# A change to a kernel

A Trainium2 kernel in Tile. Each change is traced through the code before it is run; then its result is given, and at the end why.

## The inputs

From the reference program:

~~~python
D_MODEL = 1024
BATCH = 1
SEQ = 1024
DEPTH = 2
N_A_LAYERS = DEPTH // 2
N_B_LAYERS = DEPTH - N_A_LAYERS
HG_HEADS = 8
HG_DIM = D_MODEL // HG_HEADS
HG_CHUNK = 32
SW_Q_HEADS = 16
SW_KV_HEADS = 4
SW_HEAD_DIM = D_MODEL // SW_Q_HEADS
SW_GROUP = SW_Q_HEADS // SW_KV_HEADS
SW_WINDOW = 128
REL_BUCKETS = 32
REL_MAX_DIST = 128
FFN_DIM = 2816
CONV_WIDTH = 3
ALPHA = (2.0 * DEPTH) ** 0.25
BETA = (8.0 * DEPTH) ** -0.25
LN_EPS = 1e-5
RMS_EPS = 1e-6
kernel_name = "yoco_hgrn2_swa_sink_convffn"
_drawn_inputs = setup_inputs
def setup_inputs(seed: int = 0) -> dict:
    key = jax.random.key(seed)
    ks = jax.random.split(key, 24)
    D, F = D_MODEL, FFN_DIM
    kv_dim = SW_KV_HEADS * SW_HEAD_DIM
    nrm = jax.random.normal
    x = nrm(ks[0], (BATCH, SEQ, D), jnp.float32)
    hgrn_w_in = nrm(ks[1], (N_A_LAYERS, D, 4 * D), jnp.float32) * D ** -0.5
    hgrn_w_in = hgrn_w_in.at[..., 2 * D:3 * D].multiply(BETA)
    hgrn_lb_logits = nrm(ks[2], (N_A_LAYERS + 1, D), jnp.float32) * 0.5
    hgrn_gnorm_w = 1.0 + 0.02 * nrm(ks[3], (N_A_LAYERS, HG_DIM), jnp.float32)
    hgrn_w_out = nrm(ks[4], (N_A_LAYERS, D, D), jnp.float32) * D ** -0.5 * BETA
    swa_w_q = nrm(ks[5], (N_B_LAYERS, D, D), jnp.float32) * D ** -0.5
    swa_sinks = nrm(ks[6], (N_B_LAYERS, SW_Q_HEADS), jnp.float32) * 0.5
    swa_w_out = nrm(ks[7], (N_B_LAYERS, D, D), jnp.float32) * D ** -0.5 * BETA
    shared_w_kv = nrm(ks[8], (D, 2 * kv_dim), jnp.float32) * D ** -0.5
    shared_w_kv = shared_w_kv.at[:, kv_dim:].multiply(BETA)
    rel_bias = nrm(ks[9], (REL_BUCKETS, SW_Q_HEADS), jnp.float32) * 0.5
    ffn_w_in = nrm(ks[10], (DEPTH, D, 2 * F), jnp.float32) * D ** -0.5 * BETA
    ffn_conv_w = nrm(ks[11], (DEPTH, CONV_WIDTH, 2 * F), jnp.float32) * CONV_WIDTH ** -0.5
    ffn_conv_b = nrm(ks[12], (DEPTH, 2 * F), jnp.float32) * 0.02
    ffn_w_out = nrm(ks[13], (DEPTH, F, D), jnp.float32) * F ** -0.5 * BETA
    ln_mix_g = 1.0 + 0.02 * nrm(ks[14], (DEPTH, D), jnp.float32)
    ln_mix_b = 0.02 * nrm(ks[15], (DEPTH, D), jnp.float32)
    ln_ffn_g = 1.0 + 0.02 * nrm(ks[16], (DEPTH, D), jnp.float32)
    ln_ffn_b = 0.02 * nrm(ks[17], (DEPTH, D), jnp.float32)
    return {"x": x, "hgrn_w_in": hgrn_w_in, "hgrn_lb_logits": hgrn_lb_logits,
            "hgrn_gnorm_w": hgrn_gnorm_w, "hgrn_w_out": hgrn_w_out,
            "swa_w_q": swa_w_q, "swa_sinks": swa_sinks, "swa_w_out": swa_w_out,
            "shared_w_kv": shared_w_kv, "rel_bias": rel_bias,
            "ffn_w_in": ffn_w_in, "ffn_conv_w": ffn_conv_w, "ffn_conv_b": ffn_conv_b,
            "ffn_w_out": ffn_w_out, "ln_mix_g": ln_mix_g, "ln_mix_b": ln_mix_b,
            "ln_ffn_g": ln_ffn_g, "ln_ffn_b": ln_ffn_b}
def setup_inputs(seed=0):
    import zlib
    import numpy as np
    out = dict(_drawn_inputs(seed))
    spreads = {}
    factors = {'hgrn_lb_logits': 4.483,
     'hgrn_gnorm_w': 25.717,
     'swa_sinks': 37.944,
     'rel_bias': 4.733,
     'ffn_conv_b': 8.0}
    for name, (base, spread) in spreads.items():
        noise = np.random.default_rng([zlib.crc32(name.encode()), seed]).standard_normal(out[name].shape)
        drawn = base * np.exp(spread * noise) if base else spread * noise
        out[name] = __import__('jax').numpy.asarray(drawn.astype(out[name].dtype))
    for name, factor in factors.items():
        out[name] = (out[name] * factor).astype(out[name].dtype)
    return out
~~~

## The kernel

This version passes the check below. Parts that the changes do not touch are left out, as marked.

~~~python
from contextlib import ExitStack
import numpy as np
import concourse.bass as bass
import concourse.tile as tile
from concourse import mybir
from concourse._compat import with_exitstack
from concourse.masks import make_identity
F32 = mybir.dt.float32
F32R = mybir.dt.float32r
U8 = mybir.dt.uint8
AF = mybir.ActivationFunctionType
ALU = mybir.AluOpType
P = 128
S = 1024
D = 1024
NB = S // P
KC = D // P
NH = 8
FF = 2816
NF = FF // P
ALPHA = float(4.0 ** 0.25)
LN_EPS = 1e-5
RMS_EPS = 1e-6
NEG = -3.0e38
BUCKETS = (list(range(16)) + [16] * 3 + [17] * 2 + [18] * 3 + [19] * 3 + [20] * 4 + [21] * 4
           + [22] * 5 + [23] * 6 + [24] * 6 + [25] * 7 + [26] * 8 + [27] * 10 + [28] * 10
           + [29] * 12 + [30] * 14 + [31] * 15)
def constant_arrays():
# ... lines 29 to 31 left out
    masks[:, 0] = s == t
    pair = lambda m: (s // (2 * m) == t // (2 * m)) & (s % (2 * m) < m) & (t % (2 * m) >= m)
    masks[:, 1] = pair(1)
    for j in range(2):
        masks[:, 2 + j] = pair(2) & (s % 4 == j)
    for i in range(2, 5):
        masks[:, 2 + i] = pair(1 << i)
    masks[:, 7] = t > s
    tri = np.zeros((P, 2, P), np.float32)
    tri[:, 0] = s <= t
    tri[:, 1] = s > t
    onehot = np.zeros((32, 2 * P), np.float32)
    for x in range(2 * P - 1):
        onehot[BUCKETS[(P - 1 - x) % P], x] = 1.0
    return {"masks": masks, "tri": tri, "onehot": onehot}
YA, YB, YC, YD = 5.0, 3.0, 2.2, 8.0
LEAD = [0, 3, 2, 2, 2, 2, 1, 1]
class Order:
    def __init__(self):
        self.t = 0.0
        self.chains = []
    def spawn(self, gen, delay=0.0):
        task = [self.t + delay, gen]
        self.chains.append(task)
        return task
    def step(self, task):
        try:
            wait = next(task[1])
            task[0] = self.t + wait
        except StopIteration:
            task[1] = None
            self.chains.remove(task)
    def tick(self):
        for task in sorted(self.chains, key=lambda k: k[0]):
            if task[0] <= self.t:
                self.step(task)
    def finish(self, tasks):
        for task in tasks:
            while task[1] is not None:
                self.step(task)
@with_exitstack
def trunk(ctx: ExitStack, tc: tile.TileContext, a: dict, out: bass.AP):
    nc = tc.nc
    PS = bass.MemoryType.PSUM
    od = Order()
    EN = mybir.EngineType
    cp = ctx.enter_context(tc.tile_pool(name="cp", bufs=1))
    rawp = ctx.enter_context(tc.tile_pool(name="rawp", bufs=3))
    hlp = ctx.enter_context(tc.tile_pool(name="hlp", bufs=6))
    sm = ctx.enter_context(tc.tile_pool(name="sm", bufs=2))
    mmp = ctx.enter_context(tc.tile_pool(name="mmp", bufs=4, space=PS))
    axp = ctx.enter_context(tc.tile_pool(name="axp", bufs=2, space=PS))
    drp = ctx.enter_context(tc.tile_pool(name="drp", bufs=1, space=bass.MemoryType.DRAM))
    T = cp.tile([P, NB, 2, KC, P], F32R, name="T")
    Y = cp.tile([P, 8, D], F32, name="Y")
    ident = cp.tile([P, P], F32, name="ident")
    nhalf = cp.tile([P, 1], F32, name="nhalf")
    par = cp.tile([P, 81], F32, name="par")
    cwt = cp.tile([P, 2, 4, 2 * NF], F32, name="cwt")
    lbt = cp.tile([P, 2, NH], F32, name="lbt")
    msk = cp.tile([P, 8, P], U8, name="msk")
    ones = cp.tile([P, P], F32R, name="ones")
    h2d = drp.tile([P, 8, D], F32, name="h2d")
    rbd = drp.tile([16, P, 2 * P], F32, name="rbd")
    def psmm():
        return mmp.tile([P, 512], F32, name="psmm")
    def psax():
        return axp.tile([P, 1024], F32, name="psax")
    def load(loads):
        raw = rawp.tile([P, 1024], F32, name="raw")
        for view, src in loads(raw):
            nc.sync.dma_start(view, src)
        return raw
    def unit(loads, eng=None):
        return split_raw(load(loads), eng)
    def split_raw(raw, eng=None):
        hl = hlp.tile([P, 2, 1024], F32R, name="hl")
        nc.scalar.copy(hl[:, 0, :], raw)
        (eng or nc.vector).tensor_tensor(hl[:, 1, :], raw, hl[:, 0, :].bitcast(F32), op=ALU.subtract)
        return hl
    def col_unit(w, c0, eng=None):
        wv = w.rearrange("(kc p) c -> p kc c", p=P)
        hl = unit(lambda r: [(r.rearrange("p (k c) -> p k c", k=KC), wv[:, :, c0:c0 + P])], eng)
        return hl.rearrange("p h (k c) -> p h k c", k=KC)
    def mm3(ps, st, mv, start, stop, n=512):
        nc.tensor.matmul(ps, st(0), mv(0), start=start, stop=False)
        nc.tensor.matmul(ps, st(0), mv(1), start=False, stop=False)
        nc.tensor.matmul(ps, st(1), mv(0), start=False, stop=stop)
        od.t += 3 * n / 2365.0
    def mm32(ps, lhsT, rhs, start=True, stop=True, cost=0.218, **kw):
        nc.tensor.matmul(ps, lhsT, rhs, start=start, stop=stop, **kw)
        od.t += cost
    def tr(ps, src):
        nc.tensor.transpose(ps, src, ident)
        od.t += 0.109
    def proj_T(hl, half, ps):
        v = ps.rearrange("p (a b) -> p a b", a=4)
        for kc in range(KC):
            mm3(v, lambda i: hl[:, i, kc, :], lambda i: T[:, 4 * half:4 * half + 4, i, kc, :],
                kc == 0, kc == KC - 1)
            od.tick()
    def proj_tok(us, tp, ps):
        for i in range(2):
            for kc in range(KC):
                mm3(ps[:, i * 256:(i + 1) * 256], lambda j: T[:, 2 * tp + i, j, kc, :],
                    lambda j: us[kc // 4][:, j, kc % 4, :], kc == 0, kc == KC - 1, n=256)
                od.tick()
    def split(hi, lo, src, eng=None):
        nc.scalar.copy(hi, src)
        return (eng or nc.vector).tensor_tensor(lo, src, hi.bitcast(F32), op=ALU.subtract)
    def split_scaled(hi, lo, src, scale):
        nc.scalar.activation(hi, src, AF.Copy, scale=scale)
        nc.vector.scalar_tensor_tensor(lo, src, scale, hi.bitcast(F32), op0=ALU.mult, op1=ALU.subtract)
    def ln_stats(y):
        st = sm.tile([P, 2, 6], F32, name="st")
        mv = sm.tile([P, 2], F32, name="mv")
        rs = sm.tile([P, 1], F32, name="rs")
        for i in range(2):
            nc.vector.bn_stats(st[:, i, :], y[:, i * 512:(i + 1) * 512])
        nc.vector.bn_aggr(mv, st)
        nc.vector.tensor_scalar(rs, mv[:, 1:2], 1.0, LN_EPS, op0=ALU.mult, op1=ALU.add)
        nc.gpsimd.tensor_tensor(rs, rs, nhalf, op=ALU.pow)
        return mv, rs
    hf_pool = [None, None]
    def ln_mid(tb, gcol, bcol):
        y = Y[:, tb, :]
        mv, rs = ln_stats(y)
        nc.vector.tensor_scalar(y, y, mv[:, 0:1], rs, op0=ALU.subtract, op1=ALU.mult)
        yield 9.0
        hf = hf_pool[0].tile([P, KC, P], F32, name=hf_pool[1], bufs=hf_pool[2])
        for q in range(2):
            ps = psmm()
            for k in range(4):
                tr(ps[:, k * P:(k + 1) * P], y[:, (4 * q + k) * P:(4 * q + k + 1) * P])
            for k in range(4):
                kc = 4 * q + k
                nc.scalar.activation(hf[:, kc, :], ps[:, k * P:(k + 1) * P], AF.Identity,
                                     bias=par[:, bcol + kc:bcol + kc + 1], scale=par[:, gcol + kc:gcol + kc + 1])
        split(T[:, tb, 0], T[:, tb, 1], hf)
    def ln_rows(rows, wait, spill=None):
        for tb in range(NB):
            for h in range(2):
                y = Y[:, tb, h * 512:(h + 1) * 512]
                nc.vector.tensor_tensor(y, y, rows[0][h], op=ALU.mult)
                nc.gpsimd.tensor_tensor(y, y, rows[1][h], op=ALU.add)
            if spill is not None:
                nc.sync.dma_start(spill[:, tb, :], Y[:, tb, :])
            yield wait
    def ln_last(tb, rows):
        y = Y[:, tb, :]
        mv, rs = ln_stats(y)
        if tb < NB - 1:
            nc.vector.scalar_tensor_tensor(y, y, mv[:, 0:1], rows[0], op0=ALU.subtract, op1=ALU.mult)
            nc.scalar.activation(y, y, AF.Copy, scale=rs)
            nc.gpsimd.tensor_tensor(y, y, rows[1], op=ALU.add)
            nc.sync.dma_start(out[0, tb * P:(tb + 1) * P, :], y)
        else:
            for h in range(2):
                hs = slice(h * 512, (h + 1) * 512)
                nc.vector.scalar_tensor_tensor(y[:, hs], y[:, hs], mv[:, 0:1], rows[0][:, hs],
                                               op0=ALU.subtract, op1=ALU.mult)
            for h in range(2):
                hs = slice(h * 512, (h + 1) * 512)
                nc.vector.scalar_tensor_tensor(y[:, hs], y[:, hs], rs, rows[1][:, hs], op0=ALU.mult, op1=ALU.add)
                nc.sync.dma_start(out[0, tb * P:(tb + 1) * P, hs], y[:, hs])
    def row_tiles(tiles, g, b):
        for r, v in zip(tiles, (g, b)):
            nc.sync.dma_start(r, bass.AP(tensor=v.tensor, offset=v.offset, ap=[[0, P], [1, D]]))
        return tiles
    def Y_to_T(h0, h1, t0, t1, eng=None):
        dst = T[:, t0:t1, :, h0:h1, :].rearrange("p t s k c -> p s k t c")
        split(dst[:, 0], dst[:, 1], Y[:, h0:h1, t0 * P:t1 * P].rearrange("p k (t c) -> p k t c", c=P), eng)
    def out_unit(rows, dh, u, eng=None):
        hl = unit(lambda r: [(r.rearrange("p (k c) -> p k c", k=2)[p0:p0 + n, k, :],
                              src[:, dh * 512:(dh + 1) * 512])
                             for k in range(2) for p0, n, src in rows(2 * u + k)], eng)
        return hl.rearrange("p h (k c) -> p h k c", k=2)
    def out_units(rows, dh):
        return [out_unit(rows, dh, u) for u in range(4)]
    def out_part(ps, us, tb, kcs):
        for kc in kcs:
            mm3(ps, lambda j: T[:, tb, j, kc, :], lambda j: us[kc // 2][:, j, kc % 2, :], kc == 0, kc == KC - 1)
            od.tick()
    def out_proj(us, begun, rows, resid, pool, ln):
        tasks = []
        for dh in range(2):
            if dh:
                us = out_units(rows, 1)
            for tb in range(NB):
                if dh == 0 and tb < len(begun):
                    ps = begun[tb]
                    out_part(ps, us, tb, range(KC - 1, KC))
                else:
                    ps = psmm()
                    out_part(ps, us, tb, range(KC))
                rt = pool.tile([P, 512], F32, name="c0", bufs=3)
                nc.sync.dma_start(rt, resid(tb, dh))
                nc.vector.scalar_tensor_tensor(Y[:, tb, dh * 512:(dh + 1) * 512], rt, ALPHA, ps,
                                               op0=ALU.mult, op1=ALU.add)
                if dh == 1:
                    tasks.append(od.spawn(ln(tb)))
                    od.tick()
        return tasks
    GROUPS = [[0, 1, 2], [3, 4, 5], [6, 7, 8], [9, 10, 11], [12, 13, 14], [15, 16, 17], [18, 19, 20, 21]]
    def ffn(l, ready, after_ready, rows_src, ln, fp):
        w_in, w_out = a["ffn_w_in"][l], a["ffn_w_out"][l]
        gts, wos, tasks = {}, {}, []
        def up(fc, first):
# ... lines 240 to 244 left out
            for part, half in order:
                if first and part == 0:
                    od.finish(ready[4 * half:4 * half + 4])
                    if half:
                        after_ready()
                proj_T(hls[part], half, pss[part][:, half * 512:(half + 1) * 512])
                if half == 0:
                    continue
                ci, ps = cis[part], pss[part]
                c = fp.tile([P, S], F32, name=f"c{part}", bufs=3 - part)
# ... lines 255 to 264 left out
            g = fp.tile([P, 2, S], F32R, name="g", bufs=4)
# ... lines 266 to 268 left out
        def down(gi):
            first, last = gi == 0, gi == len(GROUPS) - 1
            fcs = GROUPS[gi]
            def part(ps, tb, dh, ns):
                for n in ns:
                    mm3(ps, lambda j: gts[fcs[n]][:, j, tb * P:(tb + 1) * P],
                        lambda j: wos[fcs[n]][:, j, dh * 512:(dh + 1) * 512], n == 0, n == len(fcs) - 1)
                    od.tick()
# ... lines 277 to 308 left out
        rows = rows_src and row_tiles(pair(fp), *rows_src)
# ... lines 310 to 314 left out
    hgrn_pool = tc.tile_pool(name="hp", bufs=1, reuse_waits="tile")
    with hgrn_pool as hp:
        def ig_load(h, u):
            return load(lambda r: [(r.rearrange("p (k g c) -> p k g c", k=4, g=2)[:, :, g, :],
                                    w_iv[:, 4 * u:4 * u + 4, (2 + g) * D + h * P:(2 + g) * D + (h + 1) * P])
                                   for g in range(2)])
        def ig_split(raw, eng=None):
            return split_raw(raw, eng).rearrange("p h (k c) -> p h k c", k=4)
        VG = {}
        def ig_block(h, us, tp):
            if tp == 0:
                VG[h] = (hp.tile([P, NB, P], F32, name="V"), hp.tile([P, NB, P], F32, name="G"))
            V, G = VG[h]
            ps = psmm()
            proj_tok(us, tp, ps)
            pv = ps.rearrange("p (t g c) -> p t g c", t=2, g=2)
            ts = slice(2 * tp, 2 * tp + 2)
            nc.scalar.copy(V[:, ts, :], pv[:, :, 0, :])
            nc.scalar.activation(G[:, ts, :], pv[:, :, 1, :], AF.Sigmoid)
            nc.vector.tensor_tensor(G[:, ts, :], G[:, ts, :], pv[:, :, 1, :], op=ALU.mult)
        nc.gpsimd.memset(nhalf, -0.5)
        make_identity(nc, ident)
        one = hp.tile([P, P], F32, name="one")
        nc.gpsimd.memset(one, 1.0)
        nc.gpsimd.tensor_copy(ones, one)
        A = hp.tile([P, NB, P], F32, name="A")
        nc.gpsimd.memset(A, 0.0)
        with tc.tile_pool(name="ep", bufs=1, reuse_waits="tile") as ep:
            pr = ep.tile([81, P], F32, name="pr")
            def x_load(tb):
                nc.sync.dma_start(Y[:, tb, :], x[tb * P:(tb + 1) * P, :])
            def x_block(tb):
                ps = psax()
                for kc in range(KC):
                    tr(ps[:, kc * P:(kc + 1) * P], Y[:, tb, kc * P:(kc + 1) * P])
                split(T[:, tb, 0], T[:, tb, 1], ps.rearrange("p (k t) -> p k t", k=KC))
            def x_pair(tb):
                yield 0.0
                x_block(tb)
                yield 0.5
                x_block(tb + 1)
            warm = sm.tile([P, 1], F32, name="warm")
# ... lines 357 to 380 left out
            mf = hp.tile([P, 8, P], F32, name="kd")
# ... lines 382 to 386 left out
            lm = ep.tile([P, NH], F32, name="lm")
            le = ep.tile([P, 2, NH], F32, name="le")
# ... lines 389 to 397 left out
        def conv_params():
            yield 30.0
            for l in range(2):
                for k in range(2):
                    cr = hp.tile([88, P], F32, name="cr", bufs=2)
# ... lines 403 to 411 left out
            rb = hp.tile([32, 16], F32, name="rb")
            nc.scalar.dma_start(rb, a["rel_bias"])
            oh = hp.tile([32, 2 * P], F32, name="oh")
# ... lines 415 to 418 left out
            rl = hp.tile([16, 2 * P], F32, name="rl")
# ... lines 420 to 422 left out
        def qf(h):
            qs = hp.tile([P, S], F32, name="qs")
            fg = hp.tile([P, S], F32, name="fg")
            kp = hp.tile([P, S], F32, name="kp")
            hq = col_unit(w_in, h * P)
            hf = col_unit(w_in, D + h * P)
            for half in range(2):
                ts = slice(half * 512, (half + 1) * 512)
                ps = psmm()
                proj_T(hf, half, ps)
                nc.scalar.activation(fg[:, ts], ps, AF.Sigmoid)
                nc.vector.tensor_scalar(fg[:, ts], fg[:, ts], lbt[:, 1, h:h + 1], lbt[:, 0, h:h + 1],
                                        op0=ALU.mult, op1=ALU.add)
                nc.vector.tensor_scalar(kp[:, ts], fg[:, ts], -1.0, 1.0, op0=ALU.mult, op1=ALU.add)
                ps = psmm()
                proj_T(hq, half, ps)
                nc.scalar.activation(qs[:, ts], ps, AF.Sigmoid)
                nc.vector.tensor_tensor(qs[:, ts], qs[:, ts], ps, op=ALU.mult)
            return qs, fg, kp
        def recur(h, qs, fg, kp):
            qp = hp.tile([P, S], F32, name="qp")
            tot = hp.tile([P, S], F32, name="tot")
            def products(raw, name):
                hl = hp.tile([P, 2, raw.shape[1]], F32R, name=name)
                split(hl[:, 0, :], hl[:, 1, :], raw)
                return hl
            def column_sums(hl):
                ps = psax()
                n = hl.shape[2] // 512
                for j in range(n):
                    for k in range(2):
                        mm32(ps[:, j * 512:(j + 1) * 512], ones, hl[:, k, j * 512:(j + 1) * 512], k == 0, k == 1, 0.217)
                return ps
            def place(dst, mask, src):
                nc.vector.copy_predicated(dst, mask.unsqueeze(1).to_broadcast(list(dst.shape)), src)
            def scores(mi):
                ps = psax()
                for c in range(NB):
                    cs = slice(c * P, (c + 1) * P)
                    mm32(ps[:, cs], kp[:, cs], qp[:, cs])
                return lambda: place(A, msk[:, mi, :], ps.rearrange("p (c t) -> p c t", c=NB))
            level = [fg, 0]
            def update(i):
                m = 1 << i
                nb = S // (2 * m)
                Tm, off = level
                qv = qp.rearrange("p (b u m) -> p b u m", u=2, m=m)
                kv = kp.rearrange("p (b u m) -> p b u m", u=2, m=m)
                tv = Tm[:, off:off + 2 * nb].rearrange("p (b u) -> p b u", u=2)
                nc.vector.tensor_tensor(qv[:, :, 1, :], qv[:, :, 1, :],
                                        tv[:, :, 0:1].to_broadcast([P, nb, m]), op=ALU.mult)
                nc.gpsimd.tensor_tensor(kv[:, :, 0, :], kv[:, :, 0, :],
                                        tv[:, :, 1:2].to_broadcast([P, nb, m]), op=ALU.mult)
                noff = 0 if i == 0 else off + 2 * nb
                nc.vector.tensor_tensor(tot[:, noff:noff + nb], tv[:, :, 0], tv[:, :, 1], op=ALU.mult)
                level[:] = tot, noff
            yield 0.0
            r0 = hp.tile([P, S], F32, name="St")
            nc.gpsimd.tensor_tensor(r0, qs, kp, op=ALU.mult)
            p0 = products(r0, "p0")
            nc.vector.tensor_tensor(qp, qs, fg, op=ALU.mult)
            r1 = hp.tile([P, S // 2], F32, name="kd")
            nc.vector.tensor_tensor(r1, kp[:, 0::2], qp[:, 1::2], op=ALU.mult)
            p1 = products(r1, "p1")
            update(0)
            r2 = hp.tile([P, 2, S // 4, 2], F32, name="og")
            for j in range(2):
                nc.vector.tensor_tensor(r2[:, j], kp[:, j::4].unsqueeze(2).to_broadcast([P, S // 4, 2]),
                                        qp.rearrange("p (b u) -> p b u", u=4)[:, :, 2:], op=ALU.mult)
            yield YA
            ps = column_sums(p0)
            place(A, msk[:, 0, :], ps.rearrange("p (c t) -> p c t", c=NB))
            ps = column_sums(p1)
            place(A[:, :, 1::2], msk[:, 1, 1::2], ps[:, :512].rearrange("p (c t) -> p c t", c=NB))
            p2 = products(r2.rearrange("p j b u -> p (j b u)"), "p0")
            update(1)
            yield YB
            ps = column_sums(p2)
            for j in range(2):
                dst = A.rearrange("p c (b u) -> p c b u", u=4)[:, :, :, 2:]
                mv = msk[:, 2 + j, :].rearrange("p (b u) -> p b u", u=4)[:, :, 2:]
                place(dst, mv, ps[:, j * 512:(j + 1) * 512].rearrange("p (c b u) -> p c b u", c=NB, u=2))
            for i in range(2, 7):
                m = 1 << i
                if i < 5:
                    put = scores(2 + i)
                else:
                    ps = psax()
                    pv = ps.rearrange("p (c t) -> p c t", c=NB)
                    for c in range(NB):
                        for b in range(P // (2 * m)):
# ... lines 514 to 518 left out
                    def put():
                        for b in range(P // (2 * m)):
                            o = 2 * m * b
                            nc.scalar.copy(A[o:o + m, :, o + m:o + 2 * m], pv[o:o + m, :, o + m:o + 2 * m])
                update(i)
                put()
                yield YC
            off = level[1]
            ps = psax()
            for c in range(NB):
                cs = slice(c * P, (c + 1) * P)
                tr(ps[:, cs], kp[:, cs])
            kd = hp.tile([P, S], F32, name="kd")
            nc.scalar.copy(kd, ps)
            yield 2.2
            V, G = VG[h]
            ps = psax()
            for c in range(NB - 1):
                cs = slice(c * P, (c + 1) * P)
                mm32(ps[:, cs], kd[:, cs], V[:, c, :])
            St = hp.tile([P, NB, P], F32, name="St")
            for c in range(NB - 1):
# ... lines 541 to 543 left out
                else:
                    nc.vector.scalar_tensor_tensor(St[:, c + 1, :], St[:, c, :], tot[:, off + c:off + c + 1], pc,
                                                   op0=ALU.mult, op1=ALU.add)
            yield 2.6
            ps = psax()
            for c in range(NB):
                cs = slice(c * P, (c + 1) * P)
                mm32(ps[:, cs], A[:, c, :], V[:, c, :], stop=c == 0)
                if c:
                    mm32(ps[:, cs], qp[:, cs], St[:, c, :], start=False)
            og = hp.tile([P, NB, P], F32, name="og")
            ss = sm.tile([P, NB], F32, name="ss")
            pv = ps.rearrange("p (c t) -> p c t", c=NB)
            for c in range(NB):
                nc.scalar.activation(og[:, c, :], pv[:, c, :], AF.Square, accum_out=ss[:, c:c + 1])
            nc.gpsimd.tensor_scalar(ss, ss, 1.0 / P, RMS_EPS, op0=ALU.mult, op1=ALU.add)
            nc.gpsimd.tensor_tensor(ss, ss, nhalf.to_broadcast([P, NB]), op=ALU.pow)
            nc.vector.tensor_tensor(og, pv, G, op=ALU.mult)
            nc.vector.tensor_tensor(og, og, ss.unsqueeze(2).to_broadcast([P, NB, P]), op=ALU.mult)
            values_done[0] = h
            yield YD
            ps = psax()
            for c in range(NB):
                tr(ps[:, c * P:(c + 1) * P], og[:, c, :])
            if h < NH - 1:
                nc.scalar.activation(Y[:, h, :], ps, AF.Copy, scale=par[:, 80:81])
            else:
                split_scaled(T[:, :, 0, h, :], T[:, :, 1, h, :], ps.rearrange("p (t c) -> p t c", c=P),
                             par[:, 80:81])
        values_done = [-1]
        lead = LEAD
        q = qf(0)
        task = od.spawn(recur(0, *q))
        for h in range(1, NH):
            nq = qf(h)
            us = [ig_split(ig_load(h, u)) for u in range(2)]
            for tp in range(NB // 2):
                if tp == lead[h]:
                    od.finish([task])
                    task = od.spawn(recur(h, *nq))
                ig_block(h, us, tp)
        od.finish([params])
        wo = a["hgrn_w_out"][0]
        rows1 = lambda k: [(0, P, wo[k * P:(k + 1) * P, :])]
        for half in range(2):
            for h in range(0, NH - 1, 2):
                Y_to_T(h, min(h + 2, NH - 1), 4 * half, 4 * half + 4)
        us = out_units(rows1, 0)
        begun = []
        for tb in range(4):
            begun.append(psmm())
            out_part(begun[tb], us, tb, range(KC - 1))
        while values_done[0] < NH - 1:
            od.step(task)
        ps = psax()
        for tb in range(4, 6):
            begun.append(ps[:, (tb - 4) * 512:(tb - 3) * 512])
            out_part(begun[tb], us, tb, range(KC - 1))
        od.finish([task])
    def halves(r):
        return [r[:, :512], r[:, 512:]]
    def pair(pool):
        return [pool.tile([P, D], F32, name=f"row{i}") for i in range(2)]
    with tc.tile_pool(name="f1", bufs=1, reuse_waits="tile") as f1:
        hf_pool[:] = f1, "c1", 2
        rows = row_tiles(pair(f1), a["ln_mix_g"][0], a["ln_mix_b"][0])
        lns = out_proj(us, begun, rows1, lambda tb, dh: x[tb * P:(tb + 1) * P, dh * 512:(dh + 1) * 512], f1,
                       lambda tb: ln_mid(tb, 16, 32))
        lns = ffn(0, lns, lambda: od.spawn(ln_rows([halves(r) for r in rows], 7.0), 14.0), None, lambda tb: ln_mid(tb, 48, 64), f1)
    with tc.tile_pool(name="at", bufs=1, reuse_waits="tile") as at:
        tri = at.tile([P, 2, P], F32, name="tri")
        nc.scalar.dma_start(tri, a["tri"])
        sk = at.tile([P, 16], F32, name="sk")
        nc.scalar.dma_start(sk, bass.AP(tensor=a["swa_sinks"].tensor, offset=0, ap=[[0, P], [1, 16]]))
        bf = at.tile([P, 16, P], F32, name="bf")
        nc.scalar.dma_start(bf, bass.AP(tensor=rbd.tensor, offset=rbd.offset + P - 1,
                                        ap=[[2 * P - 1, P], [2 * P * P, 16], [1, P]]))
        hf_pool[:] = at, "W", 2
        rows = []
        for v in (a["ln_ffn_g"][0], a["ln_ffn_b"][0]):
            rows.append([at.tile([P, 512], F32, name="X", bufs=4) for _ in range(2)])
            for h in range(2):
                nc.sync.dma_start(rows[-1][h], bass.AP(tensor=v.tensor, offset=v.offset + h * 512,
                                                       ap=[[0, P], [1, 512]]))
        wkv = a["shared_w_kv"]
        wkvv = wkv.rearrange("(kc p) c -> p kc c", p=P)
        Kt = at.tile([P, 2, 2, S], F32R, name="Kt")
        Vt = at.tile([P, NB, 256], F32, name="Vt")
        khl = [col_unit(wkv, c * P, nc.gpsimd) for c in range(2)]
        us = []
        for u in range(2):
            hl = unit(lambda r: [(r.rearrange("p (k c) -> p k c", k=4), wkvv[:, 4 * u:4 * u + 4, 256:512])], nc.gpsimd)
            us.append(hl.rearrange("p h (k c) -> p h k c", k=4))
        for half in range(2):
            ts = slice(half * 512, (half + 1) * 512)
            od.finish(lns[4 * half:4 * half + 4])
            if half:
                late = od.spawn(ln_rows(rows, 0.0, h2d))
            for c in range(2):
                ps = psmm()
                proj_T(khl[c], half, ps)
                split(Kt[:, c, 0, ts], Kt[:, c, 1, ts], ps)
            for tp in range(2 * half, 2 * half + 2):
                ps = psmm()
                proj_tok(us, tp, ps)
                nc.scalar.copy(Vt[:, 2 * tp:2 * tp + 2, :], ps.rearrange("p (a b) -> p a b", a=2))
        wq = a["swa_w_q"][0].rearrange("(kc p) (h e) -> p kc h e", p=P, e=64)
        def q_unit(c):
            pp, r = divmod(c, 4)
            hl = unit(lambda t: [(t.rearrange("p (k g e) -> p k g e", k=KC, g=2)[:, :, g, :],
                                  wq[:, :, 8 * pp + 4 * g + r, :]) for g in range(2)], nc.gpsimd)
            return hl.rearrange("p h (k c) -> p h k c", k=KC)
        def q_proj(hl):
            qs = []
            yield qs
            for half in range(2):
                q = at.tile([P, 2, 512], F32R, name="q", bufs=3)
                qs.append(q)
                ps = psmm()
                v = ps.rearrange("p (a b) -> p a b", a=4)
                for kc in range(KC):
                    mm3(v, lambda i: hl[:, i, kc, :], lambda i: T[:, 4 * half:4 * half + 4, i, kc, :],
                        kc == 0, kc == KC - 1)
                    if kc == KC // 2 - 1:
                        yield
                split_scaled(q[:, 0, :], q[:, 1, :], ps, 0.125)
                yield
        def attend(c, bp, q):
            pp, r = divmod(c, 4)
            ps = psax()
            pv = ps.rearrange("p (e j s) -> p e j s", e=2, j=2)
            for jj in range(2):
                j = 2 * bp + jj
                lo = P if j == 0 else 0
                for i, k in ((0, 0), (0, 1), (1, 0)):
                    for e in range(2):
                        es = slice(64 * e, 64 * e + 64)
                        nc.tensor.matmul(pv[:, e, jj, lo:], q[bp // 2][es, i, (j % 4) * P:(j % 4 + 1) * P],
                                         Kt[es, pp, k, (j - 1) * P + lo:(j + 1) * P],
                                         start=(i, k) == (0, 0), stop=(i, k) == (1, 0))
            X = at.tile([P, 2, 2, P], F32, name="X", bufs=4)
            nc.scalar.copy(X, pv[:, :, :, P:])
            yield
            j0 = 1 if bp == 0 else 0
            for e in range(2):
                nc.vector.copy_predicated(X[:, e, j0:, :], msk[:, 7, :].unsqueeze(1).to_broadcast([P, 2 - j0, P]),
                                          pv[:, e, j0:, :P])
                if j0:
                    nc.gpsimd.affine_select(out=X[:, e, 0, :], in_=X[:, e, 0, :], compare_op=ALU.is_ge,
                                            fill=NEG, base=0, pattern=[[-1, P]], channel_multiplier=1)
            bv = bf[:, 8 * pp + r:8 * pp + r + 5:4, :]
            nc.gpsimd.tensor_tensor(X, X, bv.unsqueeze(2).to_broadcast([P, 2, 2, P]), op=ALU.add)
            yield
            nm = sm.tile([P, 2, 2], F32, name="nm")
            se = sm.tile([P, 2, 2], F32, name="se")
            dn = sm.tile([P, 2, 2], F32, name="dn")
            nc.vector.tensor_reduce(nm, X, axis=mybir.AxisListType.X, op=ALU.max)
            skv = sk[:, 8 * pp + r:8 * pp + r + 5:4].unsqueeze(2).to_broadcast([P, 2, 2])
            nc.vector.tensor_tensor(nm, nm, skv, op=ALU.max)
            nc.vector.tensor_tensor(se, skv, nm, op=ALU.subtract)
            nc.vector.tensor_scalar(nm, nm, -1.0, None, op0=ALU.mult)
            for e in range(2):
# ... lines 706 to 717 left out
            W = at.tile([P, 2, 4, P], F32, name="W", bufs=2)
            if True:
                for k in range(2):
                    nc.vector.tensor_tensor(W[:, k], pt.rearrange("p (g s) -> p g s", g=4),
                                            tri[:, k, :].unsqueeze(1).to_broadcast([P, 4, P]), op=ALU.mult)
            yield
            po = psmm()
            for jj in range(2):
                j = 2 * bp + jj
                for e in range(2):
                    kvc = (2 * pp + e) * 64
                    o = po[64 * e:64 * e + 64, jj * P:(jj + 1) * P]
                    mm32(o, Vt[:, j, kvc:kvc + 64], W[:, 0, 2 * e + jj, :], stop=j == 0)
                    if j:
                        mm32(o, Vt[:, j - 1, kvc:kvc + 64], W[:, 1, 2 * e + jj, :], start=False)
            if c < 7:
                nc.scalar.copy(Y[:, c, bp * 256:(bp + 1) * 256], po[:, :256])
            else:
                split(T[:, 2 * bp:2 * bp + 2, 0, c, :], T[:, 2 * bp:2 * bp + 2, 1, c, :],
                      po[:, :256].rearrange("p (a b) -> p a b", a=2))
            yield
        wo2 = a["swa_w_out"][0]
        def rows2(k):
            pp, r = divmod(k, 4)
            return [(64 * e, 64, wo2[(8 * pp + 4 * e + r) * 64:(8 * pp + 4 * e + r + 1) * 64, :]) for e in range(2)]
        begun = []
        def last_filler():
            yield us
            begun.extend([psmm(), psmm()])
            out_part(begun[0], us, 0, range(3))
            yield
            out_part(begun[0], us, 0, range(3, 6))
            Y_to_T(0, 6, 2, 4, nc.gpsimd)
            yield
            out_part(begun[1], us, 1, range(3))
            Y_to_T(6, 7, 0, 4)
            Y_to_T(0, 3, 4, 8, nc.gpsimd)
            yield
            out_part(begun[1], us, 1, range(3, 6))
            Y_to_T(3, 6, 4, 8, nc.gpsimd)
            yield
        hl = q_unit(0)
        g = q_proj(hl)
        q = next(g)
        hl = q_unit(1)
        for _ in g:
            pass
        flight = []
        us = []
        with tc.manual_schedule(engines={EN.PE, EN.Activation, EN.DVE, EN.Pool}):
            for c in range(8):
                fill = q_proj(hl) if c < 7 else last_filler()
                nq = next(fill)
                if c < 6:
                    hl = q_unit(c + 2)
                for bp in range(4):
                    old = flight[0] if len(flight) > 1 else None
                    it = attend(c, bp, q)
                    next(it)
                    if flight:
                        next(flight[-1])
                    if old:
                        next(old)
                    next(it)
                    if flight:
                        next(flight[-1])
                    next(fill)
                    if c == 6 and bp == 3:
                        Y_to_T(0, 3, 0, 2)
                        Y_to_T(3, 6, 0, 2, nc.gpsimd)
                    if c == 6:
                        us.append(out_unit(rows2, 0, bp, nc.gpsimd))
                    if old:
                        next(old)
                        flight.pop(0)
                    flight.append(it)
                q = nq
            a30, a31 = flight
            ps = psax()
            begun.extend([ps[:, :512], ps[:, 512:]])
            next(a31)
            next(a30)
            out_part(begun[0], us, 0, [6])
            out_part(begun[1], us, 1, [6])
            next(a31)
            out_part(begun[2], us, 2, range(2))
            next(a30)
            out_part(begun[2], us, 2, range(2, 6))
            next(a31)
            Y_to_T(6, 7, 4, 8)
            out_part(begun[2], us, 2, [6])
            out_part(begun[3], us, 3, range(4))
            next(a31)
            out_part(begun[3], us, 3, range(4, 7))
    with tc.tile_pool(name="f2", bufs=1, reuse_waits="tile") as f2:
        hf_pool[:] = f2, "c1", 2
        rows = row_tiles(pair(f2), a["ln_mix_g"][1], a["ln_mix_b"][1])
        lns = out_proj(us, begun, rows2, lambda tb, dh: h2d[:, tb, dh * 512:(dh + 1) * 512], f2,
                       lambda tb: ln_mid(tb, 24, 40))
        ffn(1, lns, lambda: od.spawn(ln_rows([halves(r) for r in rows], 7.0), 14.0), (a["ln_ffn_g"][1], a["ln_ffn_b"][1]), ln_last, f2)
_INS = ["x", "hgrn_w_in", "hgrn_lb_logits", "hgrn_gnorm_w", "hgrn_w_out", "swa_w_q", "swa_sinks", "swa_w_out",
        "shared_w_kv", "rel_bias", "ffn_w_in", "ffn_conv_w", "ffn_conv_b", "ffn_w_out",
        "ln_mix_g", "ln_mix_b", "ln_ffn_g", "ln_ffn_b"]
def build(arrays):
    import concourse.bacc as bacc
    nc = bacc.Bacc("TRN2", target_bir_lowering=False, num_devices=1, dynamic_dma_scratch_size=1024)
    aps = {n: nc.dram_tensor(f"in_{n}_dram", v.shape, mybir.dt.from_np(v.dtype), kind="ExternalInput").ap()
           for n, v in arrays.items()}
    out = nc.dram_tensor("out_0_dram", (1, S, D), F32, kind="ExternalOutput").ap()
    with tile.TileContext(nc) as tc, tc.manual_schedule(engines={mybir.EngineType.PE}):
        trunk(tc, aps, out)
    return nc
def kernel(**inputs):
    from concourse.bass_utils import run_bass_kernel_spmd
    arrays = {n: np.ascontiguousarray(inputs[n]) for n in _INS}
    arrays.update(constant_arrays())
    nc = build(arrays)
    r = run_bass_kernel_spmd(nc, [{f"in_{n}_dram": v for n, v in arrays.items()}], core_ids=[0])
    return r.results[0]["out_0_dram"]
~~~

## The check

Each version is built for the chip and then run in the instruction-level simulator with its race detector on. The run must end, and the outputs must be finite and agree with the reference within bounds. A version can fail by a data race, a semaphore race, a deadlock, NaN or inf, wrong values, a read of memory that it has not written, or a refusal by the build. The simulator fills memory that was never written with NaN and refuses most reads of bytes that still belong to an earlier tile. Tile gives a tile its slot at its first write; tiles of one tag take their slots in the order in which the code first writes them, while other ready work may be reordered; a deadlock over slots is found when the kernel is built.

## Change 1, to the kernel above

~~~diff
--- before.py
+++ after.py
@@ -45,6 +45,8 @@
         onehot[BUCKETS[(P - 1 - x) % P], x] = 1.0
     return {"masks": masks, "tri": tri, "onehot": onehot}
 YA, YB, YC, YD = 5.0, 3.0, 2.2, 8.0
+WL = 8.0
+WR = 2.0
 LEAD = [0, 3, 2, 2, 2, 2, 1, 1]
 class Order:
     def __init__(self):
@@ -156,8 +158,10 @@
     def ln_mid(tb, gcol, bcol):
         y = Y[:, tb, :]
         mv, rs = ln_stats(y)
-        nc.vector.tensor_scalar(y, y, mv[:, 0:1], rs, op0=ALU.subtract, op1=ALU.mult)
-        yield 9.0
+        for q in range(2):
+            yq = y[:, q * 512:(q + 1) * 512]
+            nc.vector.tensor_scalar(yq, yq, mv[:, 0:1], rs, op0=ALU.subtract, op1=ALU.mult)
+        yield WL
         hf = hf_pool[0].tile([P, KC, P], F32, name=hf_pool[1], bufs=hf_pool[2])
         for q in range(2):
             ps = psmm()
@@ -167,7 +171,8 @@
                 kc = 4 * q + k
                 nc.scalar.activation(hf[:, kc, :], ps[:, k * P:(k + 1) * P], AF.Identity,
                                      bias=par[:, bcol + kc:bcol + kc + 1], scale=par[:, gcol + kc:gcol + kc + 1])
-        split(T[:, tb, 0], T[:, tb, 1], hf)
+            ks = slice(4 * q, 4 * q + 4)
+            split(T[:, tb, 0, ks], T[:, tb, 1, ks], hf[:, ks])
     def ln_rows(rows, wait, spill=None):
         for tb in range(NB):
             for h in range(2):
@@ -568,8 +573,9 @@
             if h < NH - 1:
                 nc.scalar.activation(Y[:, h, :], ps, AF.Copy, scale=par[:, 80:81])
             else:
-                split_scaled(T[:, :, 0, h, :], T[:, :, 1, h, :], ps.rearrange("p (t c) -> p t c", c=P),
-                             par[:, 80:81])
+                pv = ps.rearrange("p (t c) -> p t c", c=P)
+                for t in range(0, NB, 2):
+                    split_scaled(T[:, t:t + 2, 0, h, :], T[:, t:t + 2, 1, h, :], pv[:, t:t + 2], par[:, 80:81])
         values_done = [-1]
         lead = LEAD
         q = qf(0)
@@ -634,19 +640,26 @@
         for u in range(2):
             hl = unit(lambda r: [(r.rearrange("p (k c) -> p k c", k=4), wkvv[:, 4 * u:4 * u + 4, 256:512])], nc.gpsimd)
             us.append(hl.rearrange("p h (k c) -> p h k c", k=4))
-        for half in range(2):
+        def k_part(half):
             ts = slice(half * 512, (half + 1) * 512)
-            od.finish(lns[4 * half:4 * half + 4])
-            if half:
-                late = od.spawn(ln_rows(rows, 0.0, h2d))
             for c in range(2):
                 ps = psmm()
                 proj_T(khl[c], half, ps)
                 split(Kt[:, c, 0, ts], Kt[:, c, 1, ts], ps)
-            for tp in range(2 * half, 2 * half + 2):
-                ps = psmm()
-                proj_tok(us, tp, ps)
-                nc.scalar.copy(Vt[:, 2 * tp:2 * tp + 2, :], ps.rearrange("p (a b) -> p a b", a=2))
+        def v_part(tp):
+            ps = psmm()
+            proj_tok(us, tp, ps)
+            nc.scalar.copy(Vt[:, 2 * tp:2 * tp + 2, :], ps.rearrange("p (a b) -> p a b", a=2))
+        with tc.manual_schedule(engines={EN.PE, EN.Activation, EN.DVE, EN.Pool}):
+            od.finish(lns[:4])
+            k_part(0)
+            for tp in range(3):
+                od.finish(lns[2 * tp:2 * tp + 2])
+                v_part(tp)
+            od.finish(lns[6:])
+            late = od.spawn(ln_rows(rows, WR, h2d))
+            k_part(1)
+            v_part(3)
         wq = a["swa_w_q"][0].rearrange("(kc p) (h e) -> p kc h e", p=P, e=64)
         def q_unit(c):
             pp, r = divmod(c, 4)
~~~

### Trace

1. The diff, hunk by hunk.
 - New constants `WL = 8.0`, `WR = 2.0`.
 - `ln_mid`: the normalise is cut into two 512-column DVE ops on `Y[:, tb]`; the yield is 8.0.
 - `ln_mid`: the split to `T[:, tb]` is done per four kc, inside the q loop.
 - `recur`, last head: `split_scaled` from one psax tile is cut into four pairs of t.
 - K/V projections: `k_part` and `v_part` run in a new order inside `manual_schedule` of PE, ACT, DVE and Pool. `late` is spawned with wait `WR` instead of 0.0. Touched: `Kt`, `Vt`, `Y`, `h2d`, and the `X` tag tiles in `rows`.

2. `ln_mid` normalise. q=0 covers columns 0..511 and q=1 covers 512..1023, so all of `y` is written once. `mv[:, 0:1]` and `rs` are [P,1] F32 scalars as before. The transposes for q read columns `(4q+k)*P`, that is, the half that op q wrote, and tracked dependencies order them. Closed.

3. `ln_mid` split. `ks = slice(4q, 4q+4)`; `T[:, tb, 0, ks]` is [P,4,P], and `hf[:, ks]` has the same shape. The activations for kc 4q..4q+3 stand just above in the same q trip, so every byte of `hf` that is read has been written. After q=1 kc 0..7 are covered. Closed.

4. `recur`. t takes 0, 2, 4, 6; `pv[:, t:t+2]` is [P,2,128], matching `T[:, t:t+2, 0, h, :]`. DVE has one PSUM tensor input (`src`) and one SBUF input (`hi`), which respects the Trainium skill's PSUM limit of one tensor input per VectorE instruction. `pv` is rebound after its last earlier use in that generator. Closed.

5. K/V order. `od.finish(lns[:4])` fills T blocks 0..3; `k_part(0)` reads blocks 0..3. v_part(0) reads 0,1; v_part(1) reads 2,3; v_part(2) follows `od.finish(lns[4:6])` and reads 4,5. `od.finish(lns[6:])` precedes `k_part(1)` (4..7) and `v_part(3)` (6,7). `Kt` halves 0 and 1 and all four `Vt` pairs get written. PSUM comes from `psmm`, one tile at a time, evacuated right after. The ln generators may also be stepped by ticks within these, but each one's psmm tiles are allocated and read inside one step. At most one outer psmm tile is open meanwhile, and the pool has four. Closed.

6. `late`: does it complete in time? It is advanced only by `od.tick()`, since no printed line calls `od.finish([late])`. `ln_rows` handles one tb per step and yields `WR`, so `task[0] = od.t + 2.0`. All eight ln tasks are finished at the spawn; take the spawn time as 0.
 - `k_part(1)`: two `proj_T` of 8 mm3, each adding 3*512/2365 = 0.6495, a tick after each. That is 16 ticks.
 - Tick 1, t=0.649: tb 0, next due 2.649. Tick 4 is 2.598, too early; tick 5, t=3.247: tb 1, due 5.247. Tick 8 is 5.196; tick 9, t=5.845: tb 2, due 7.845. Tick 12 is 7.794; tick 13, t=8.443: tb 3, due 10.443. Tick 16 is 10.392, too early.
 - `v_part(3)`: 2*8 mm3 at n=256, each 0.3247. Tick 1, t=10.716: tb 4, due 12.716. Tick 7 is 12.665; tick 8, t=12.989: tb 5, due 14.989. Tick 14 is 14.938; tick 15, t=15.262: tb 6, due 17.262. Tick 16 is 15.587, too early.
 So tb 7 has not been emitted when the block ends. With wait 0.0, eight ticks would have sufficed.

7. Where is tb 7 emitted? `q_unit` calls `unit`, with no tick. `q_proj` calls `mm3` directly, with no tick. The printed part of `attend` has none (lines 706 to 717 are left out). The next printed tick is in `out_part`, called from `last_filler`, which runs at c=7.

8. Does the delay damage `Y`? Attention writes `Y[:, c]` only for c<7, and tb 7 works on `Y[:, 7]`; c=7 goes to T. The values in `Y[:, 7]` are therefore not overwritten. The spill to `h2d[:, 7]` is still emitted before `out_proj` reads it. No fault here.

9. Does the delay hold a slot? The row tiles are `at.tile([P, 512], F32, name="X", bufs=4)`, four of them, filling all four slots of tag `X`. `attend` allocates `X = at.tile([P, 2, 2, P], F32, name="X", bufs=4)`, the same tag, first written by `nc.scalar.copy(X, pv[:, :, :, P:])`. For attend(0, 0) that copy takes the fifth slot request and needs a row tile to be released. A release depends on all accessors of the tile, and tb 7 reads all four: `rows[0][h]` on DVE, `rows[1][h]` on Pool. None of the four can be released before tb 7.

10. Can tb 7 run ahead of the copy? The attend loop is in `manual_schedule` with PE, Activation, DVE and Pool, so those engines keep the written order. On DVE, attend(0, 0) writes `nc.vector.copy_predicated(X[:, e, j0:, :], ...)` before its second yield, and that needs the X copy. tb 7's DVE multiply is written much later, at c=7. Chain: X copy waits for the row slot; the slot waits for tb 7's multiply and add; the DVE multiply stands behind copy_predicated in the fixed queue; copy_predicated waits for the X copy. This closes a cycle. Even a tick hidden in lines 706 to 717 would come after that copy_predicated, so the cycle would remain.

11. Could a timing error save it? The shortfall is 17.262 against 15.587, a margin of 1.7, more than five v ticks. No other chain is shown adding to `od.t` there: `params` was finished before `out_proj`. The FFN's `ln_rows` would add no `od.t` even if alive, as it has no matmul. The count holds.

12. Weighing. The split arithmetic and the new K/V order close. `WR = 2.0` leaves the last `ln_rows` step outstanding past the point where attention reuses the `X` slots, and fixed engine order makes the wait circular on every schedule. The forecast is a slot deadlock found when the kernel is built, at the first `X` of attend(0, 0).

Verdict before the run: it deadlocks (chance of passing: 4 in 100).

### Result

The version deadlocked.

~~~text
DeadlockException: Deadlock detected!
Tile raw_11109 (needed by I-11110, InstDMACopy from kernel.py::105) is waiting for a slot of tag 'raw' (without tag= or offset=, a tile's tag is its name) of pool 'rawp' (bufs=3); all of that tag's slots are held by raw_10299, raw_10569, raw_10839.
Tile X_10099 (needed by I-10100, InstTensorCopy from kernel.py::698) is waiting for a slot of tag 'X' (without tag= or offset=, a tile's tag is its name) of pool 'at' (bufs=4); all of that tag's slots are held by X_9578, X_9579, X_9582, X_9583.
Tile psax_10171 (needed by I-10172, InstMatmult from kernel.py::694) is waiting for a slot of tag 'psax' (without tag= or offset=, a tile's tag is its name) of pool 'axp' (bufs=2); all of that tag's slots are held by psax_10086, psax_10124.
If the tiles on a line above must be live at the same time, raise bufs= for their tag or give some of them another tag.
  line 847, in kernel: nc = build(arrays)
  line 840, in build: with tile.TileContext(nc) as tc, tc.manual_schedule(engines={mybir.EngineType.PE}):
~~~

## Trying a fix

Steps 9 and 10 found it: X_10099, needed by I-10100 at line 698, waits on row tiles X_9578, X_9579, X_9582 and X_9583, which tb 7 still reads. The repair tried here is to emit that step before `attend`; `od.finish([late])` does so and keeps `WR`.

~~~diff
--- before.py
+++ after.py
@@ -661,4 +661,5 @@
             k_part(1)
             v_part(3)
+            od.finish([late])
         wq = a["swa_w_q"][0].rearrange("(kc p) (h e) -> p kc h e", p=P, e=64)
         def q_unit(c):
~~~

No row read now stands behind an `attend` in a fixed queue, so the four `X` slots can be released and the waits on `raw` and `psax` should fall with them. The step for tb 7 needs no new tile and reads a block whose normalisation is finished. The remaining risk is a fault in the new fixed K/V order that this deadlock hid; the trace finds none there. Chance of passing: 90 in 100.

The patched version passed the check.

The run confirms that emitting block 7 before attention removes the deadlock and that the new K/V order passes with it; no hunk was tested alone, and the patched version was not run on a chip. The patch cures the fault. It gives up only the `WR` spacing before block 7. The same call just before the attention loop, after `q_proj` has been drained, would also precede the first `X`.

## Why change 1 failed

The rule, from Tile: a tile's slot is freed only after all accessors of the tile, so no read of the tile may stand in a fixed queue behind an instruction that needs the slot, or behind one that waits for that instruction. Before the change the wait was 0.0: eight of the 48 ticks after the spawn (16 for K, 32 for two V pairs) emitted all eight blocks, well ahead of attention, although no line finished `late`.

On a chip. The build stops while the instructions are being ordered, so no program exists and nothing reaches a chip.

The trace in hindsight. Steps 6, 9 and 10 decided it, and they hold: the recounted times 10.392, 15.262, 15.587 and 17.262 are right to within 0.001, and the margin is more than five v ticks. Steps 7 and 8 rest partly on left-out lines; step 10 shows that a tick inside the hidden lines of `attend` would come too late anyway. The patched version passed with `WR` still 2.0, so what was missing was the last step before attention, and no second fault was hidden behind it.

To carry over. When a change slows a time-driven emitter or moves it under a fixed engine order, count its ticks up to the first reuse of the tag whose slots its tiles hold. If a step can remain, check whether its instructions stand, on any ordered engine, behind the reuse or behind an instruction that waits for it. Here the reuse is on Activation, and the remaining multiply stands on DVE behind `copy_predicated`, which waits for the copy.
